# A change to a kernel

A Trainium2 kernel in raw Bass. Each change is traced through the code before it is run; then its result is given, and at the end why.

## The inputs

From the reference program:

~~~python
D_MODEL = 1024
BATCH = 1
SEQ = 512
DEPTH = 1
HEAD_DIM = 64
DSA_HEADS = 8
DIFF_HEADS = 4
DIFF_DIM = 64
IDX_HEADS = 8
IDX_DIM = 64
TOPK_MAX = 256
D_FF = 4 * D_MODEL
ROPE_THETA = 10000.0
EPS = 1e-6
Q_BLOCK = 128
NEG = -1e30
DSA_W = DSA_HEADS * HEAD_DIM
DIFF_W = DIFF_HEADS * 2 * DIFF_DIM
MIX_W = DSA_W + DIFF_W
IN_SIZES = (DSA_W, DSA_W, DSA_W,
            IDX_HEADS * IDX_DIM, IDX_DIM, IDX_HEADS,
            DIFF_W, DIFF_W, DIFF_W)
IN_COLS = int(sum(IN_SIZES))
SPLIT_POINTS = tuple(int(v) for v in np.cumsum(IN_SIZES)[:-1])
f32 = jnp.float32
N_HEADS_ATTN = 8
N_KV_HEADS = 2
HEAD_DIM_ATTN = 64
ATTN_GROUP = N_HEADS_ATTN // N_KV_HEADS
WINDOW = 128
ATTN_BLOCK = WINDOW
N_REL_BUCKETS = 32
REL_MAX_DISTANCE = 128
N_HEADS_MLSTM = 4
HEAD_DIM_MLSTM = 128
MLSTM_CHUNK = 64
CONV_WIDTH = 5
ATTN_Q_W = N_HEADS_ATTN * HEAD_DIM_ATTN
ATTN_KV_W = N_KV_HEADS * HEAD_DIM_ATTN
MLSTM_W = N_HEADS_MLSTM * HEAD_DIM_MLSTM
MLSTM_GATE_W = 2 * 2 * N_HEADS_MLSTM
def setup_inputs(seed=0):
    out = dict(first_inputs(seed))
    for name, value in second_inputs(seed + 1).items():
        if name != "x":
            out[name + "_2"] = value
    return out
def setup_inputs(seed=0):
    import zlib
    import numpy as np
    out = dict(_drawn_inputs(seed))
    spreads = {}
    factors = {'g_post_mix': 2.721,
     'g_pre_mlp': 2.857,
     'g_post_mlp': 2.903,
     'lambda_q1': 8.0,
     'norm1_g_2': 8.0,
     'attn_q_gain_2': 8.0,
     'attn_k_gain_2': 8.0,
     'attn_sink_2': 8.0,
     'rel_bias_table_2': 2.926,
     'mlstm_conv_b_2': 64.0,
     'mlstm_out_gain_2': 8.0,
     'merge_b_2': 8.0,
     'norm2_g_2': 4.714,
     'b_router_group_2': 5.27,
     'b_router_expert_2': 7.163}
    for name, (base, spread) in spreads.items():
        noise = np.random.default_rng([zlib.crc32(name.encode()), seed]).standard_normal(out[name].shape)
        drawn = base * np.exp(spread * noise) if base else spread * noise
        out[name] = __import__('jax').numpy.asarray(drawn.astype(out[name].dtype))
    for name, factor in factors.items():
        out[name] = (out[name] * factor).astype(out[name].dtype)
    return out
~~~

## The kernel

This version passes the check below. Parts that the changes do not touch are left out, as marked.

~~~python
import math
from contextlib import ExitStack
import numpy as np
import concourse.bass as bass
from concourse import mybir
F32 = mybir.dt.float32
I32 = mybir.dt.int32
ALU = mybir.AluOpType
ACT = mybir.ActivationFunctionType
AX = mybir.AxisListType
P = 128
D = 1024
SEQ = 512
NT = SEQ // P
KT = D // P
# ... lines 16 to 26 left out
DM = 128
MROWS = 36
NE, NG, EPG = 32, 4, 8
DE = 512
BLK = 96
NBLK = -(-SEQ // BLK)
N_SMALL = 26
MAXJOBS = 2 * SEQ // BLK
BLOCKS = NE + MAXJOBS
ROWS = BLOCKS * BLK
QA, KA, VA, QI, KI, WI, QD, KD, VD = 0, 512, 1024, 1536, 2048, 2112, 2120, 2632, 3144
QA2, KVA2, QM, KM, VM, OM, GM, MG = 0, 512, 768, 1280, 1792, 2304, 2816, 2832
def build(nc, io, out):
    ctx = ExitStack()
    with ctx:
        def sb(name, shape, dt=F32):
            return ctx.enter_context(nc.sbuf_tensor(name, shape, dt))
        def sem(name):
            return ctx.enter_context(nc.semaphore(name))
        ps = ctx.enter_context(nc.psum_tensor("ps", [P, 8, 512], F32))
        W = sb("W", [P, 6 * 4096])
        ring = [W[:, s * 4096:(s + 1) * 4096] for s in range(2)]
        R = W[:, 2 * 4096:]
        expert_w = [[W[:, (3 * s + j) * 4096:(3 * s + j + 1) * 4096] for j in range(3)] for s in (1, 0)]
        x = sb("x", [P, NT, D])
        hT = sb("hT", [P, KT, SEQ])
        mix = sb("mix", [P, NT, D])
        yT = sb("yT", [P, KT, SEQ])
        cbuf = sb("cbuf", [P, 8 * 516])
        stage = sb("stage", [P, 2, D])
        smb = sb("smb", [P, 4, 512])
        ptb = sb("ptb", [P, 2, 512])
        gb = sb("gb", [P, D])
        ident = sb("ident", [P, P])
        cmask = sb("cmask", [P, 512])
        fmask = sb("fmask", [P, P])
        rope = yT[:, 0:2, :]
# ... lines 64 to 126 left out
        late = 32 * BLK
# ... lines 128 to 131 left out
        br = sb("br", [P, NG + NE])
        lg = cbuf[:, 0:NT * (NG + NE)].rearrange("p (i c) -> p i c", i=NT)
        msel = cbuf[:, 256:256 + 3 * NT * NE].rearrange("p (q i e) -> p q i e", q=3, i=NT)
# ... lines 135 to 147 stand in the diff
            n = int(np.prod(shape))
            a = rcur[0]
            rcur[0] += n
            assert rcur[0] <= 1024
            v = rtw[:, a:a + n]
            names = "abc"[:len(shape)]
            if len(shape) == 1:
                return v
            return v.rearrange(f"p ({' '.join(names)}) -> p {' '.join(names)}", **dict(zip(names, shape)))
        r_place = work(8)
        r_gm, r_low, r_v1, r_v2, r_dv, r_x2 = (work(NT) for _ in range(6))
        r_gd, r_ge, r_eq4, r_hg = (work(NT, NG) for _ in range(4))
        r_e, r_e2, r_eq8, r_h1, r_h2 = (work(NT, EPG) for _ in range(5))
        r_sel = work(NT, EPG, NG)
        r_off, r_rank, r_row = work(NE), work(NT, NE), work(NT, NE)
# ... lines 163 to 178 stand in the diff
            return w[:, a:a + n].rearrange("(k p) c -> p k c", p=P)
        chunks = [cols_of(w1, a, n) for a, n in
# ... lines 181 to 215 left out
        y_done, x_ready = sem("y_done"), sem("x_ready")
# ... lines 217 to 229 left out
            sem("em_ready"))
        mb_done, nmd_done, wexp_done, qk_done, sw_done, num_done, hsum_done = (
# ... lines 232 to 247 stand in the diff
        gather = [sem(f"gather{s}") for s in range(2)]
        y_store = [sem(f"y_store{s}") for s in range(2)]
        idcol_ready, xt_done, xT_ready, gu_done, silu_done, hte_ready, down_done, ys_ready = (
            sem("idcol_ready"), sem("xt_done"), sem("xT_ready"), sem("gu_done"), sem("silu_done"),
            sem("hte_ready"), sem("down_done"), sem("ys_ready"))
        ov = {n: sem(f"over_{n}") for n in
              ("wg", "wu", "wd", "id", "gather", "xt", "xT", "gu", "silu", "hte", "down", "ys", "store", "free")}
        y_gather = [sem(f"y_gather{s}") for s in range(4)]
        add_done, out_store = sem("add_done"), sem("out_store")
        G1 = [("rope", 0, c, qiT[:, c, :]) for c in range(4)]
        G1 += [("ki", 1, 0, kiT), ("wi", 1, 0, None)]
        N_IDX_FROM = len(G1)
        for chunk, dst in ((2, qdT), (3, kdT)):
            G1 += [("rope", chunk, c, dst[:, c, :]) for c in range(4)]
        G1 += [("val", 4, i, vd[:, i, :]) for i in range(NT)]
        for chunk, dst in ((5, qaT), (6, kaT)):
            G1 += [("rope", chunk, c, dst[:, c, :]) for c in range(4)]
# ... lines 265 to 267 left out
        G2 += [("conv", b + 1, c) for c in range(4)] + [("conv", b + 2, c) for c in range(4)]
        G2 += [("vm", b + 3, i) for i in range(NT)]
# ... lines 270 to 275 stand in the diff
            cm = cmask[:, 512 - w:512]
            for h in range(4):
# ... lines 278 to 330 left out
        def _(sp):
            for i in range(NT):
                sp.dma_start(x[:, i, :], io["x"][0, i * P:(i + 1) * P, :]).then_inc(x_load[i], 16)
            def load(c, src):
                if c >= 2:
                    sp.wait_ge(*chunk_done[c - 2])
                k, n = src.shape[1], src.shape[2]
                sp.dma_start(ring_view(c, k, n), src).then_inc(ring_load[c % 2], 16)
# ... lines 339 to 344 left out
            with sp.Fori(0, 3) as it:
                for s in range(2):
                    sp.wait_ge(up_done, it * 8 + 4 * (s + 1))
# ... lines 348 to 355 left out
            for half in range(2):
# ... lines 357 to 360 left out
                sp.wait_ge(*chunk_done[c - 2])
# ... lines 362 to 368 left out
            views = [[expert_w[s][j].rearrange("p (k n) -> p k n", k=k) for j, k in enumerate((8, 8, 4))] for s in range(2)]
            source = [io[nm_].rearrange("l e (k p) n -> (l e) p k n", p=P) for nm_ in names]
            loads = (wg_load, wu_load, wd_load)
            sp.wait_ge(turn_evac, 40)
            for j in range(3):
                sp.dma_start(views[0][j], source[j][0]).then_inc(loads[j][0], 16)
            slot_free = {c % 2: chunk_done[c] for c in (C_WO2, C_WO2 + 1)}
            first = C_WO2 % 2
            for j in (first, 1 - first, 2):
                sp.wait_ge(*(slot_free[j] if j < 2 else (u_done, 8)))
                sp.dma_start(views[1][j], source[j][1]).then_inc(loads[j][1], 16)
            for i in range(NT):
                sp.wait_ge(turn_src, 4 * NORM[T_N2] + i + 1)
                sp.dma_start(h_dram[i * P:(i + 1) * P, :], stage[:, i % 2, :]).then_inc(h_store[i % 2], 16)
# ... lines 383 to 393 stand in the diff
            with sp.If(n > 0):
                with sp.Fori(0, n) as j:
                    ex = sp.value_load(jobs[0:1, bass.ds(j, 1)], min_val=0, max_val=NE - 1)
                    sp.wait_ge(ov["free"], j + 1)
                    for q, nm_ in enumerate(("wg", "wu", "wd")):
                        sp.dma_start(views[0][q], source[q][ex]).then_inc(ov[nm_], 16)
            for i in range(NT):
                sp.wait_ge(add_done, NT + i + 1)
                sp.dma_start(out[0, i * P:(i + 1) * P, :], x[:, i, :]).then_inc(out_store, 16)
            sp.wait_ge(out_store, 16 * NT)
        @block.gpsimd
        def _(pool):
            step = [0]
            def then(ins):
                step[0] += 1
                ins.then_inc(zero_ready, 1)
                pool.wait_ge(zero_ready, step[0])
            for t, v in ((ident, 0.0), (cmask, 0.0), (fmask, 0.0), (ones, 0.0)):
                then(pool.memset(t[:, :], v))
            then(pool.affine_select(out=ident[:, :], in_=ident[:, :], compare_op=ALU.not_equal, fill=1.0,
                                    base=0, pattern=[[-1, P]], channel_multiplier=1))
            then(pool.affine_select(out=cmask[:, 384:512], in_=cmask[:, 384:512], compare_op=ALU.is_ge, fill=NEG,
                                    base=0, pattern=[[-1, P]], channel_multiplier=1))
            then(pool.affine_select(out=fmask[:, :], in_=fmask[:, :], compare_op=ALU.is_ge, fill=NEG,
# ... lines 418 to 435 stand in the diff
            then(pool.memset(one_row, 1.0))
            for dr in range(2):
                then(pool.affine_select(out=selr[:, 4 * dr:4 * dr + 4, :], in_=selr[:, 4 * dr:4 * dr + 4, :],
                                        compare_op=ALU.not_equal, fill=1.0, base=-32 * dr,
                                        pattern=[[-1, 4], [0, P]], channel_multiplier=1))
            pool.memset(GL[:, :, :, :], 0.0).then_inc(const_ready, 1)
            pool.wait_ge(bline_ready, 1)
            pool.dma_start(l_dram, bline.unsqueeze(1).broadcast_to([8, P, 512])).then_inc(bline_store, 16)
            pool.wait_ge(bline_store, 16)
            skew = bass.AP(tensor=l_dram.tensor, offset=P - 1, ap=[[511, P], [P * 512, 8], [1, 3 * P]])
# ... lines 446 to 448 left out
            pool.wait_ge(u_done, 8)
            then(pool.memset(allone, 1.0))
            then(pool.memset(ltri, 0.0))
            then(pool.affine_select(out=ltri, in_=ltri, compare_op=ALU.is_ge, fill=1.0,
                                    base=0, pattern=[[-1, P]], channel_multiplier=1))
# ... lines 454 to 468 stand in the diff
                pool.wait_ge(h_store[s], 16 * (NT // 2))
            def fetch(e, s):
                pool.tensor_copy(idcol[:, s:s + 1], idsT[:, bass.ds(e, 1)]).then_inc(idcol_ready, 1)
                pool.wait_ge(idcol_ready, e + 1)
                pool.sem_inc(fetches, 1)
                pool.indirect_dma_start(out=xs[0:BLK, s, :], out_offset=None, in_=h_dram,
                                        in_offset=bass.IndirectOffsetOnAxis(ap=idcol[:, s:s + 1], axis=0)).then_inc(gather[s], 16)
            for e in range(2):
                fetch(e, e)
            with pool.Fori(0, NE // 2 - 1) as it:
                for s in range(2):
                    pool.wait_ge(xt_done, it * 2 + (s + 1))
# ... lines 481 to 483 left out
            with pool.If(n > 0):
                with pool.Fori(0, n) as j:
                    pool.tensor_copy(idcol[:, 2:3], idsT[:, bass.ds(j + NE, 1)]).then_inc(ov["id"], 1)
                    pool.wait_ge(ov["id"], j + 1)
                    pool.sem_inc(fetches, 1)
                    pool.indirect_dma_start(out=xs[0:BLK, 0, :], out_offset=None, in_=h_dram,
                                            in_offset=bass.IndirectOffsetOnAxis(ap=idcol[:, 2:3], axis=0)).then_inc(ov["gather"], 16)
                    pool.wait_ge(ov["store"], j * 16 + 16)
            for s in range(2):
# ... lines 493 to 501 stand in the diff
        def _(pe):
            free_when = {}
            def take(*banks):
                for b in banks:
# ... lines 506 to 509 left out
            def turn(n):
                for i in range(NT):
                    src = (mix if n in (T_MIX, T_BR) else None)
# ... lines 513 to 535 left out
            def group(bank, wait, value):
                take(bank)
                free_when[bank] = (wait, value)
# ... lines 539 to 541 left out
            for g, (kind, c, j, _) in enumerate(G1):
# ... lines 543 to 552 left out
                elif kind == "val":
# ... lines 554 to 556 left out
                    for k in range(KT):
                        ins = pe.matmul(ps[:, bank, :], hT[:, k, j * P:(j + 1) * P], wv[:, k, :],
                                        start=(k == 0), stop=(k == KT - 1))
                else:
                    group(bank, wi_done, 1)
                    wv = ring_view(c, KT, 72)
                    for i in range(NT):
                        for k in range(KT):
# ... lines 565 to 574 stand in the diff
                                  kiT[r:r + 64, 0:(i + 1) * P], start=True, stop=True).then_inc(idx_done, 1)
            def attention(us):
                us = list(us)
                def scores(un):
                    for c, (q, k, _) in enumerate(un["maps"]):
# ... lines 580 to 642 left out
            with pe.Fori(0, 4) as it:
                for s in range(2):
                    pe.wait_ge(ring_load[s], it * 16 + 16 * ((C_UP + s) // 2 + 1))
                    for j in range(4):
                        f = 4 * s + j
                        pe.wait_ge(up_free, it * 8 + (f + 1))
# ... lines 649 to 796 left out
            pe.wait_ge(u_done, 8)
# ... lines 798 to 808 left out
            pe.wait_ge(sel_ready, 1)
# ... lines 810 to 812 left out
                              start=(j == 0), stop=(j == i))
            for j in range(NT):
# ... lines 815 to 822 stand in the diff
                for k in range(KT):
                    ins = pe.transpose(ps[:, k // 4, (k % 4) * BLK:(k % 4 + 1) * BLK],
                                       src[:, k * P:(k + 1) * P], ident[0:BLK, 0:BLK])
                ins.then_inc(ready_sem, 1)
            wviews = [[expert_w[s][j].rearrange("p (k n) -> p k n", k=k) for j, k in enumerate((8, 8, 4))] for s in range(2)]
            def products(s, part, bank):
                for j in range(4):
                    for k in range(KT):
                        ins = pe.matmul(ps[:, bank, j * BLK:(j + 1) * BLK], wviews[s][part][:, k, j * P:(j + 1) * P],
                                        xsT[:, s, k, :], start=(k == 0), stop=(k == KT - 1))
                return ins
            def down(s, bank):
                for half in range(2):
                    for k in range(4):
                        ins = pe.matmul(ps[0:BLK, bank + half, :], hTe[:, s, k, :],
                                        wviews[s][2][:, k, half * 512:(half + 1) * 512], start=(k == 0), stop=(k == 3))
                return ins
            def expert(e, s, turns_of, first=False, last=False):
                pe.wait_ge(xT_ready, e + 1)
# ... lines 842 to 848 stand in the diff
                    t = 1 - s
                    pe.wait_ge(gather[t], (turns_of + s) * 16 + 16)
                    turn_tokens(xs[0:BLK, t, :], xt_done)
                pe.wait_ge(hte_ready, e + 1)
                pe.wait_ge(wd_load[s], turns_of * 16 + 16)
                down(s, 4 + 2 * s).then_inc(down_done, 1)
            pe.wait_ge(gather[0], 16)
            turn_tokens(xs[0:BLK, 0, :], xt_done)
            for e in range(2):
                expert(e, e, 0, first=(e == 0))
            with pe.Fori(1, NE // 2 - 1) as it:
                for s in range(2):
                    pe.wait_ge(ys_ready, it * 2 + (s - 1))
# ... lines 862 to 865 left out
            pe.wait_ge(job_ready, 1)
            pe.wait_ge(ys_ready, NE)
            n = pe.value_load(njobs[0:1, 0:1], min_val=0, max_val=MAXJOBS)
            pe.sem_inc(ov["free"], 1)
            with pe.If(n > 0):
                with pe.Fori(0, n) as j:
                    pe.wait_ge(ov["gather"], j * 16 + 16)
                    turn_tokens(xs[0:BLK, 0, :], ov["xt"])
                    pe.wait_ge(ov["xT"], j + 1)
                    pe.wait_ge(ov["wg"], j * 16 + 16)
                    products(0, 0, 2)
                    pe.wait_ge(ov["wu"], j * 16 + 16)
                    products(0, 1, 3).then_inc(ov["gu"], 1)
                    pe.wait_ge(ov["hte"], j + 1)
                    pe.wait_ge(ov["wd"], j * 16 + 16)
                    down(0, 4).then_inc(ov["down"], 1)
                    pe.wait_ge(ov["ys"], j + 1)
                    pe.sem_inc(ov["free"], 1)
        @block.scalar
        def _(act):
            steps = [0]
            def then(ins):
                steps[0] += 1
                ins.then_inc(ac, 1)
                act.wait_ge(ac, steps[0])
# ... lines 891 to 922 left out
            def norm(n, i):
# ... lines 924 to 926 left out
                else:
                    act.wait_ge(x_ready, {T_MLP: 0, T_N1: 4, T_N2: 12}[n] + i + 1)
# ... lines 929 to 950 left out
            for g, (kind, _, _, dst) in enumerate(G1):
                bank = 4 + g % 4
                if kind in ("rope", "ki"):
# ... lines 954 to 956 left out
                    for r in range(4 if kind == "rope" else 2):
# ... lines 958 to 962 left out
                        act.wait_ge(rope_done, swaps)
                        act.activation(kiT[64:128, :], kiT[0:64, :], ACT.Copy).then_inc(ki_dup, 1)
# ... lines 965 to 972 stand in the diff
                        act.activation(rbuf[:, q % 2, 0:(i + 1) * P], ps[:, q % 4, 0:(i + 1) * P], ACT.Relu
                                       ).then_inc(relu_done, 1)
            def attention(us):
                us = list(us)
# ... lines 977 to 1015 left out
            with act.Fori(0, 4) as it:
                for f in range(8):
                    act.wait_ge(up_done, it * 8 + (f + 1))
                    act.activation(smb[:, f % 4, :], ps[:, 4 + f % 4, :], ACT.Relu).then_inc(up_relu, 1)
# ... lines 1020 to 1024 left out
            def silu(c):
# ... lines 1026 to 1092 left out
            for a in range(NT + 1):
                if a < NT:
                    if a >= 2:
                        act.wait_ge(mss_done, a - 1)
                    act.activation(stage[:, a % 2, 0:512], mix[:, a, 512:1024], ACT.Square).then_inc(msq_done, 1)
                if a >= 1:
                    act.wait_ge(mss_done, a)
                    at = 16 + 4 * (a - 1)
# ... lines 1101 to 1103 left out
            for half in range(2):
                for br_ in range(2):
                    for j in range(4):
# ... lines 1107 to 1109 left out
                        if half:
                            act.wait_ge(u_done, j + 1)
                        b_ = 8 * br_ + 4 * half + j
                        act.activation(gates[:, br_, j, :], ps[:, bank, :], ACT.Sigmoid, bias=mergeb[:, b_:b_ + 1]
                                       ).then_inc(gate_sig, 1)
            for i in range(NT):
                norm(T_N2, i)
            for n in range(2):
                act.wait_ge(r_exp, n + 1)
                if n == 0:
                    act.activation(r_ge, r_gd, ACT.Exp).then_inc(r_exp_done, 1)
# ... lines 1121 to 1127 stand in the diff
                if not first:
                    act.wait_ge(y_store[s], turns_of * 16)
                act.activation(ys[0:BLK, s, :].rearrange("p (a b) -> p a b", a=2), ps[0:BLK, 4 + 2 * s:6 + 2 * s, :],
                               ACT.Copy).then_inc(ys_ready, 1)
                act.wait_ge(ys_ready, e + 1)
                act.dma_start(y_dram[bass.ds(e * BLK, BLK), :], ys[0:BLK, s, :]).then_inc(y_store[s], 16)
# ... lines 1134 to 1138 left out
            act.wait_ge(job_ready, 1)
# ... lines 1140 to 1142 left out
            with act.If(n > 0):
                with act.Fori(0, n) as j:
                    act.wait_ge(ov["gu"], j + 1)
                    act.activation(sg[:, 0, :, :].rearrange("p k t -> p (k t)"), ps[:, 2, 0:4 * BLK], ACT.Silu
                                   ).then_inc(ov["silu"], 1)
                    act.wait_ge(ov["down"], j + 1)
                    act.activation(ys[0:BLK, 0, :].rearrange("p (a b) -> p a b", a=2), ps[0:BLK, 4:6, :],
                                   ACT.Copy).then_inc(ov["ys"], 1)
                    act.wait_ge(ov["ys"], j + 1)
                    act.dma_start(y_dram[bass.ds(j * BLK + NE * BLK, BLK), :], ys[0:BLK, 0, :]).then_inc(ov["store"], 16)
                    act.wait_ge(ov["store"], j * 16 + 16)
        @block.vector
        def _(dve):
            steps = [0]
            def then(ins):
                steps[0] += 1
                ins.then_inc(dv, 1)
                dve.wait_ge(dv, steps[0])
            def bc(col_, n):
                return col_.unsqueeze(len(col_.shape)).broadcast_to(list(col_.shape) + [n])
# ... lines 1163 to 1199 left out
            def add_normed(e, n, i):
# ... lines 1201 to 1209 left out
                dve.tensor_tensor(x[:, i, :], x[:, i, :], st, ALU.add).then_inc(x_ready, 1)
# ... lines 1211 to 1235 left out
            for g, (kind, _, _, dst) in enumerate(G1):
                bank = 4 + g % 4
                if kind in ("rope", "ki"):
                    n = P if kind == "rope" else HD
                    d_ = dst if kind == "rope" else kiT[0:HD, :]
# ... lines 1241 to 1244 left out
                    dve.tensor_tensor(d_, ps[0:n, bank, :], rope[0:n, 0, :], ALU.mult)
                    then(dve.tensor_tensor(sw, sw, rope[0:n, 1, :], ALU.mult))
                    dve.tensor_tensor(d_, d_, sw, ALU.add).then_inc(rope_done, 1)
# ... lines 1248 to 1256 stand in the diff
                        if h == 0:
                            dve.tensor_scalar(row, rbuf[:, q % 2, 0:w], wi[:, i, h:h + 1], None, ALU.mult
                                              ).then_inc(comb_done, 1)
                        else:
                            dve.wait_ge(comb_done, q)
                            dve.scalar_tensor_tensor(out=row, in0=rbuf[:, q % 2, 0:w], scalar=wi[:, i, h:h + 1],
                                                     in1=row, op0=ALU.mult, op1=ALU.add).then_inc(comb_done, 1)
                        if h == 7:
                            dve.wait_ge(comb_done, q + 1)
                            then(dve.tensor_scalar(row, row, IDX_SCALE, None, ALU.mult))
# ... lines 1267 to 1273 stand in the diff
                pass
            def attention(us):
                us = list(us)
                def scores(un):
                    w = un["w"]
                    for c, (_, _, mask) in enumerate(un["maps"]):
# ... lines 1280 to 1283 left out
                        dve.tensor_tensor_reduce(smb[:, m % 4, 0:w], ps[:, m % 4, 0:w], mask, 1.0, LOWEST,
                                                 ALU.add, ALU.max, mx[:, m:m + 1]).then_inc(masked, 1)
# ... lines 1286 to 1292 left out
                def difference(un):
# ... lines 1294 to 1299 left out
                    dve.scalar_tensor_tensor(out=a_, in0=b_, scalar=den[:, m + 1:m + 2], in1=a_,
                                             op0=ALU.mult, op1=ALU.add).then_inc(diff_done, 1)
# ... lines 1302 to 1312 left out
                def diff_squares(un):
                    i = un["tile"]
                    dve.wait_ge(o_sq, i + 1)
                    dve.tensor_reduce(hss[:, 4 * i:4 * i + 4], stage[:, 0, 0:512].rearrange("p (h e) -> p h e", h=4),
                                      AX.X, ALU.add).then_inc(o_ss, 1)
                def diff_outputs(un):
# ... lines 1319 to 1321 left out
                    dve.tensor_tensor(mix[:, i, 512:1024].rearrange("p (h e) -> p h e", h=4),
                                      ps[:, bank, :].rearrange("p (h e) -> p h e", h=4),
                                      bc(hrs[:, 4 * i:4 * i + 4], P), ALU.mult).then_inc(o_evac, 1)
# ... lines 1325 to 1347 left out
            with dve.Fori(0, 4) as it:
                for f in range(8):
                    dve.wait_ge(up_relu, it * 8 + (f + 1))
                    dve.tensor_tensor(uT[:, bass.ds(it * 8 + f, 1), :], smb[:, f % 4:f % 4 + 1, :],
                                      smb[:, f % 4:f % 4 + 1, :], ALU.mult).then_inc(up_free, 1)
# ... lines 1353 to 1359 left out
            dve.tensor_tensor(bline, ps[0:8, 0, :], wmask, ALU.add).then_inc(bline_ready, 1)
# ... lines 1361 to 1436 left out
            def masked_m(r):
# ... lines 1438 to 1441 left out
                dve.tensor_tensor(nmd[:, r % 2, :, :], ps[:, 4 + r % 2, :].rearrange("p (j t) -> p j t", j=NT),
                                  tri.unsqueeze(1).broadcast_to([P, NT, P]), ALU.add).then_inc(nmd_done, 1)
# ... lines 1444 to 1451 left out
            def head_sum(r):
# ... lines 1453 to 1460 left out
                at = slice(512 + h * DM, 512 + (h + 1) * DM)
# ... lines 1462 to 1482 left out
            for a in range(NT + 1):
                if a < NT:
                    dve.wait_ge(msq_done, a + 1)
                    at = 16 + 4 * a
                    dve.tensor_reduce(hss[:, at:at + 4], stage[:, a % 2, 0:512].rearrange("p (h e) -> p h e", h=4),
                                      AX.X, ALU.add).then_inc(mss_done, 1)
                if a >= 1:
                    i = a - 1
                    at = 16 + 4 * i
# ... lines 1492 to 1494 left out
                    dve.tensor_tensor(mv, mv, bc(hrs[:, at:at + 4], DM), ALU.mult).then_inc(mnorm_done, 1)
# ... lines 1496 to 1498 left out
            for half in range(2):
                for j in range(4):
                    bo = 4 * half + j
                    dve.wait_ge(y_done, 16 + bo + 1)
                    dve.wait_ge(gate_sig, 8 * half + 4 + j + 1)
# ... lines 1504 to 1506 left out
                    dve.tensor_tensor(a_, a_, b_, ALU.add).then_inc(u_done, 1)
            for half in range(2):
                for i in range(NT):
                    dve.wait_ge(y_done, 24 + 4 * half + i + 1)
                    at = x[:, i, half * 512:(half + 1) * 512]
                    dve.tensor_tensor(at, at, ps[:, 2 * i + half, :], ALU.add).then_inc(x_ready, 1)
# ... lines 1513 to 1529 left out
            dve.tensor_tensor(r_gd, gl, bc(r_gm, NG), ALU.subtract).then_inc(r_exp, 1)
# ... lines 1531 to 1542 left out
            dve.tensor_tensor(msel[:, 2, :, :], msel[:, 0, :, :], msel[:, 1, :, :], ALU.add).then_inc(sel_ready, 1)
# ... lines 1544 to 1550 left out
            dve.wait_ge(rank_done, 1)
# ... lines 1552 to 1558 left out
            then(dve.tensor_tensor(r_ov, r_ov, iot[:, 0:NE], ALU.subtract))
            then(dve.tensor_scalar(r_ov, r_ov, float(NE - 1), float(BLK), ALU.add, ALU.mult))
            then(dve.tensor_scalar(r_off, iot[:, 0:NE], float(BLK), None, ALU.mult))
            ranks = ps[:, 5, 0:NT * NE].rearrange("p (i e) -> p i e", i=NT)
            over = msel[:, 2, :, :]
            then(dve.tensor_scalar(over, ranks, float(BLK), None, ALU.is_ge))
            then(dve.tensor_tensor(over, over, r_ov.unsqueeze(1).broadcast_to([P, NT, NE]), ALU.mult))
            then(dve.tensor_tensor(r_rank, ranks, r_off.unsqueeze(1).broadcast_to([P, NT, NE]), ALU.add))
# ... lines 1567 to 1577 stand in the diff
            then(dve.tensor_reduce(j_ex, j_le, AX.X, ALU.add))
# ... lines 1579 to 1614 stand in the diff
        "attn_q_gain_2", "attn_k_gain_2", "attn_sink_2", "rel_bias_table_2", "mlstm_conv_w_2",
        "mlstm_conv_b_2", "mlstm_gate_b_2", "mlstm_out_gain_2", "w_branch_attn_2", "w_branch_mlstm_2",
# ... lines 1617 to 1632 left out
def kernel(**inputs):
# ... lines 1634 to 1638 left out
    for name, a in {**given, **shape_constants()}.items():
        arrays[f"in_{name}"] = a
        io[name] = nc.dram_tensor(f"in_{name}", a.shape, mybir.dt.from_np(a.dtype), kind="ExternalInput").ap()
# ... lines 1642 to 1645 left out
~~~

## The check

Each version is built for the chip and then run in the instruction-level simulator with its race detector on. The run must end, and the outputs must be finite and agree with the reference within bounds. A version can fail by a data race, a semaphore race, a deadlock, NaN or inf, wrong values, a read of memory that it has not written, or a refusal by the build. The simulator fills memory that was never written with NaN and refuses most reads of bytes that still belong to an earlier tile.

## Change 1, to the kernel above

~~~diff
--- before.py
+++ after.py
@@ -135,13 +135,12 @@
         wpos = sb("wpos", [P, 2, NT])
         ipos = sb("ipos", [P, 2, NT], I32)
         tokid = sb("tokid", [P, NT])
-        iot = sb("iot", [P, 64])
+        iot = sb("iot", [P, P])
         idsT = cbuf[0:BLK, 1024:1024 + BLOCKS].bitcast(I32)
         idcol = sb("idcol", [BLK, 3], I32)
         jobs = sb("jobs", [1, MAXJOBS], I32)
         njobs = sb("njobs", [1, 1], I32)
-        iti = sb("iti", [P, 64], I32)
-        vzero = mix[0:BLOCKS, 0, 0:BLK]
+        iti = mix[:, 0, 0:P].bitcast(I32)
         rtw = ptb[:, :, :].rearrange("p a b -> p (a b)")
         rcur = [0]
         def work(*shape):
@@ -163,16 +162,20 @@
         r_ov, r_t, r_cum = work(NE), work(NE), work(NE)
         jw = smb[0:1, 3, :]
         j_ex = jw[:, 0:MAXJOBS]
+        r_rows = work(2, NT)
+        r_blk = work(2 * NT)
+        place_hot = cbuf[:, 1280:1280 + 2 * NT * BLK].rearrange("p (n r) -> p n r", n=2 * NT)
+        block_tok, from_block = (cbuf[:, a:a + 2 * NT * BLOCKS].rearrange("p (n b) -> p n b", n=2 * NT)
+                                 for a in (1280 + 2 * NT * P, 1280 + 2 * NT * (P + BLOCKS)))
         j_le = smb[0:1, 2, 0:MAXJOBS * NE].rearrange("p (j e) -> p j e", e=NE)
         xs = mix[:, 0:2, :]
         ys = mix[:, 2:4, :]
         xsT = yTw[:, 0:16 * BLK].rearrange("p (s k t) -> p s k t", s=2, k=KT)
         hTe = yTw[:, 16 * BLK:24 * BLK].rearrange("p (s k t) -> p s k t", s=2, k=4)
         sg = yTw[:, 24 * BLK:32 * BLK].rearrange("p (s k t) -> p s k t", s=2, k=4)
-        yg = hT[:, :, :].rearrange("p (a c) t -> p a (c t)", a=4)
+        yg = [hT[:, :, :].rearrange("p (a c) t -> p a (c t)", a=4), expert_w[0][0].rearrange("p (a c) -> p a c", a=4)]
         h_dram = nc.dram_tensor("h_scratch", (SEQ, D), F32, kind="Internal").ap()
         y_dram = nc.dram_tensor("y_scratch", (ROWS, D), F32, kind="Internal").ap()
-        id_dram = nc.dram_tensor("id_scratch", (ROWS, 1), F32, kind="Internal").ap()
         l_dram = nc.dram_tensor("bias_scratch", (8, P, 512), F32, kind="Internal").ap()
         w1, w2 = io["w_in"][0], io["w_in_2"][0]
         def cols_of(w, a, n):
@@ -232,16 +235,15 @@
             sem("mb_done"), sem("nmd_done"), sem("wexp_done"), sem("qk_done"), sem("sw_done"),
             sem("num_done"), sem("hsum_done"))
         msq_done, mss_done, mstd_done, mnorm_done = sem("msq_done"), sem("mss_done"), sem("mstd_done"), sem("mnorm_done")
-        gate_sig, u_done = sem("gate_sig"), sem("u_done")
+        gate_done, gate_sig, u_done = sem("gate_done"), sem("gate_sig"), sem("u_done")
         logits_done, lg_ready, r_exp, r_exp_done = (
             sem("logits_done"), sem("lg_ready"), sem("r_exp"), sem("r_exp_done"))
         h_store = [sem(f"h_store{s}") for s in range(2)]
-        sel_ready, rank_done, pos_ready, id_zero, id_scatter, y_zero = (
-            sem("sel_ready"), sem("rank_done"), sem("pos_ready"), sem("id_zero"), sem("id_scatter"), sem("y_zero"))
+        sel_ready, rank_done, slots_ready, y_zero = (
+            sem("sel_ready"), sem("rank_done"), sem("slots_ready"), sem("y_zero"))
         wr_load = sem("wr_load")
         fetches = sem("fetches")
-        id_load, idT_done, ids_ready, job_ready = (
-            sem("id_load"), sem("idT_done"), sem("ids_ready"), sem("job_ready"))
+        idT_done, ids_ready, job_ready = sem("idT_done"), sem("ids_ready"), sem("job_ready")
         wg_load = [sem(f"wg_load{s}") for s in range(2)]
         wu_load = [sem(f"wu_load{s}") for s in range(2)]
         wd_load = [sem(f"wd_load{s}") for s in range(2)]
@@ -270,6 +272,10 @@
         G2 += [("qnorm", b + 4, c) for c in range(4)] + [("knorm", b + 5, 0), ("va2", b + 5, 0)]
         G2 += [("om", b + 6, c) for c in range(4)]
         IDX = [(i, h) for i in range(1, NT) for h in range(8)]
+        def idx_part(g):
+            n = 3 * (g - N_IDX_FROM)
+            return list(enumerate(IDX))[n:n + 3] if n >= 0 else []
+        IDX_END = N_IDX_FROM + len(IDX) // 3
         units = []
         for i in range(NT):
             w = (i + 1) * P
@@ -383,11 +389,9 @@
             with sp.Fori(0, NE // 2 - 1) as it:
                 for s in range(2):
                     e = it * 2 + (2 + s)
-                    sp.wait_ge(gu_done, it * 2 + (s + 1))
-                    for j in range(2):
+                    for j, used in enumerate((gate_done, gu_done, down_done)):
+                        sp.wait_ge(used, it * 2 + (s + 1))
                         sp.dma_start(views[s][j], source[j][e]).then_inc(loads[j][s], 16)
-                    sp.wait_ge(down_done, it * 2 + (s + 1))
-                    sp.dma_start(views[s][2], source[2][e]).then_inc(loads[2][s], 16)
             sp.wait_ge(job_ready, 1)
             sp.wait_ge(down_done, NE)
             n = sp.value_load(njobs[0:1, 0:1], min_val=0, max_val=MAXJOBS)
@@ -418,18 +422,15 @@
                                     base=0, pattern=[[1, P]], channel_multiplier=-1))
             for r in range(2):
                 then(pool.memset(ones[64 * r:64 * r + 64, 64 * r:64 * r + 64], 1.0))
-            then(pool.iota(iti[:, :], pattern=[[1, 64]], base=0, channel_multiplier=0))
+            then(pool.iota(iti[:, :], pattern=[[1, P]], base=0, channel_multiplier=0))
             then(pool.tensor_copy(iot[:, :], iti[:, :]))
             then(pool.iota(iti[:, 0:NT], pattern=[[P, NT]], base=0, channel_multiplier=1))
             then(pool.tensor_copy(tokid[:, :], iti[:, 0:NT]))
-            then(pool.memset(vzero[:, :], 0.0))
-            pool.dma_start(id_dram.rearrange("(p n) o -> p (n o)", p=BLOCKS), vzero[:, :]).then_inc(id_zero, 16)
-            pool.wait_ge(id_zero, 16)
             pool.memset(gcol[:, 1, 0:4], 1.0).then_inc(const_ready, 1)
             pool.dma_start(gb[:, :], io["g_post_mix"].partition_broadcast(P).rearrange("p o d -> p (o d)")).then_inc(gb_load, 16)
+            pool.wait_ge(x_ready, 4)
             pool.dma_start(y_dram[NE * BLK:ROWS, :].rearrange("(s j) (q c) -> s (j q) c", s=BLK, c=256),
                            cmask[0:BLK, 0:256].unsqueeze(1).broadcast_to([BLK, 4 * MAXJOBS, 256])).then_inc(y_zero, 16)
-            pool.wait_ge(x_ready, 4)
             pool.dma_start(gb[:, :], io["g_post_mlp"].partition_broadcast(P).rearrange("p o d -> p (o d)")).then_inc(gb_load, 16)
             pool.wait_ge(x_ready, 8)
             then(pool.memset(yT[0:MROWS, :, :], 0.0))
@@ -454,15 +455,6 @@
             for dst, name in ((wr[:, :, 0:NG], "w_router_group_2"), (wr[:, :, NG:NG + NE], "w_router_expert_2")):
                 pool.dma_start(dst, io[name][0].rearrange("(k p) e -> p k e", p=P), allow_slow_non_contiguous=True
                                ).then_inc(wr_load, 16)
-            pool.wait_ge(id_zero, 16)
-            pool.wait_ge(pos_ready, 1)
-            for c in range(2):
-                for i in range(NT):
-                    pool.indirect_dma_start(out=id_dram, out_offset=bass.IndirectOffsetOnAxis(ap=ipos[:, c, i:i + 1], axis=0),
-                                            in_=tokid[:, i:i + 1], in_offset=None,
-                                            bounds_check=ROWS - 1).then_inc(id_scatter, 16)
-            pool.wait_ge(id_scatter, 16 * 2 * NT)
-            pool.dma_start(smb[0:BLOCKS, 0, 0:BLK], id_dram.rearrange("(r s) o -> r (s o)", r=BLOCKS)).then_inc(id_load, 16)
             pool.wait_ge(y_zero, 16)
             pool.wait_ge(ids_ready, 1)
             for s in range(2):
@@ -493,9 +485,7 @@
                 pool.wait_ge(y_store[s], 16 * (NE // 2))
             for c in range(2):
                 for i in range(NT):
-                    if c:
-                        pool.wait_ge(add_done, i + 1)
-                    pool.indirect_dma_start(out=yg[:, i, :], out_offset=None, in_=y_dram,
+                    pool.indirect_dma_start(out=yg[c][:, i, :], out_offset=None, in_=y_dram,
                                             in_offset=bass.IndirectOffsetOnAxis(ap=ipos[:, c, i:i + 1], axis=0),
                                             bounds_check=ROWS - 1).then_inc(y_gather[i], 16)
         @block.tensor
@@ -565,10 +555,10 @@
                             ins = pe.matmul(ps[:, bank, 8 * i:8 * i + 8], hT[:, k, i * P:(i + 1) * P],
                                             wv[:, k, HD:72], start=(k == 0), stop=(k == KT - 1))
                 ins.then_inc(proj_done, 1)
-                if g + 1 == N_IDX_FROM:
+                if idx_part(g):
                     pe.wait_ge(rope_done, 5)
                     pe.wait_ge(ki_dup, 1)
-                    for q, (i, h) in enumerate(IDX):
+                    for q, (i, h) in idx_part(g):
                         group(q % 4, relu_done, q + 1)
                         r = 64 * (h % 2)
                         pe.matmul(ps[:, q % 4, 0:(i + 1) * P], qiT[r:r + 64, h // 2, i * P:(i + 1) * P],
@@ -815,8 +805,11 @@
                 ins = pe.matmul(ps[:, 5, NT * NE:(NT + 1) * NE], allone, msel[:, 2, j, :],
                                 start=(j == 0), stop=(j == NT - 1))
             ins.then_inc(rank_done, 1)
-            pe.wait_ge(id_load, 16)
-            pe.transpose(ps[0:BLK, 6, 0:BLOCKS], smb[0:BLOCKS, 0, 0:BLK], ident[0:BLOCKS, 0:BLOCKS]).then_inc(idT_done, 1)
+            pe.wait_ge(slots_ready, 1)
+            for n in range(2 * NT):
+                ins = pe.matmul(ps[0:BLK, 6, 0:BLOCKS], place_hot[:, n, :], block_tok[:, n, :],
+                                start=(n == 0), stop=(n == 2 * NT - 1))
+            ins.then_inc(idT_done, 1)
             pe.wait_ge(ids_ready, 1)
             take(0, 1, 2, 3)
             def turn_tokens(src, ready_sem):
@@ -842,7 +835,7 @@
                 if not first:
                     pe.wait_ge(hte_ready, e)
                 pe.wait_ge(wg_load[s], turns_of * 16 + 16)
-                products(s, 0, 2)
+                products(s, 0, 2).then_inc(gate_done, 1)
                 pe.wait_ge(wu_load[s], turns_of * 16 + 16)
                 products(s, 1, 3).then_inc(gu_done, 1)
                 if not last:
@@ -965,8 +958,8 @@
                 elif kind == "val":
                     act.wait_ge(proj_done, g + 1)
                     act.activation(dst, ps[:, bank, :], ACT.Copy).then_inc(val_done, 1)
-                if g + 1 == N_IDX_FROM:
-                    for q, (i, h) in enumerate(IDX):
+                if idx_part(g):
+                    for q, (i, h) in idx_part(g):
                         act.wait_ge(idx_done, q + 1)
                         if q >= 2:
                             act.wait_ge(comb_done, q - 1)
@@ -1121,7 +1114,7 @@
                 else:
                     act.activation(r_x2, r_dv, ACT.Exp).then_inc(r_exp_done, 1)
             def expert(e, s, turns_of, first=False):
-                act.wait_ge(gu_done, e + 1)
+                act.wait_ge(gate_done, e + 1)
                 act.activation(sg[:, s, :, :].rearrange("p k t -> p (k t)"), ps[:, 2, 0:4 * BLK], ACT.Silu
                                ).then_inc(silu_done, 1)
                 act.wait_ge(down_done, e + 1)
@@ -1248,9 +1241,9 @@
                 elif kind == "wi":
                     dve.wait_ge(proj_done, g + 1)
                     dve.tensor_copy(wi[:, :, :], ps[:, bank, 0:32].rearrange("p (i h) -> p i h", i=NT)).then_inc(wi_done, 1)
-                if g + 1 == N_IDX_FROM:
+                if idx_part(g):
                     dve.wait_ge(wi_done, 1)
-                    for q, (i, h) in enumerate(IDX):
+                    for q, (i, h) in idx_part(g):
                         w = (i + 1) * P
                         dve.wait_ge(relu_done, q + 1)
                         row = idx_s[:, i - 1, 0:w]
@@ -1267,7 +1260,7 @@
                             diag = idx_s[:, i - 1, w - P:w]
                             then(dve.scalar_tensor_tensor(out=diag, in0=cmask[:, 384:512], scalar=LOWEST / NEG,
                                                           in1=diag, op0=ALU.mult, op1=ALU.add))
-                if g >= N_IDX_FROM and kind == "rope":
+                if g >= IDX_END:
                     for _ in range(3):
                         next(steps_left, None)
             for _ in steps_left:
@@ -1567,11 +1560,24 @@
             then(dve.tensor_tensor(r_rank, r_rank, over, ALU.add))
             for c in range(2):
                 then(dve.tensor_tensor(r_row, msel[:, c, :, :], r_rank, ALU.mult))
-                then(dve.tensor_reduce(r_low, r_row, AX.X, ALU.add))
-                ins = dve.tensor_copy(ipos[:, c, :], r_low)
-                if c == 0:
-                    then(ins)
-            ins.then_inc(pos_ready, 1)
+                then(dve.tensor_reduce(r_rows[:, c, :], r_row, AX.X, ALU.add))
+            rows8 = r_rows.rearrange("p c i -> p (c i)")
+            all_blocks = [P, 2 * NT, BLOCKS]
+            then(dve.tensor_scalar(block_tok[:, 0, :], iot[:, 0:BLOCKS], float(BLK), None, ALU.mult))
+            then(dve.tensor_tensor(from_block, bc(rows8, BLOCKS), block_tok[:, 0:1, :].broadcast_to(all_blocks), ALU.is_ge))
+            then(dve.tensor_reduce(r_blk, from_block, AX.X, ALU.add))
+            then(dve.tensor_tensor(block_tok, bc(r_blk, BLOCKS),
+                                   iot[:, 1:BLOCKS + 1].unsqueeze(1).broadcast_to(all_blocks), ALU.is_equal))
+            for c in range(2):
+                at = block_tok[:, NT * c:NT * (c + 1), :]
+                dve.tensor_tensor(at, at, bc(tokid[:, :], BLOCKS), ALU.mult)
+            then(dve.tensor_scalar(r_blk, r_blk, -1.0, float(-BLK), ALU.add, ALU.mult))
+            then(dve.tensor_tensor(r_blk, r_blk, rows8, ALU.add))
+            dve.tensor_tensor(place_hot, bc(r_blk, BLK), iot[:, 0:BLK].unsqueeze(1).broadcast_to([P, 2 * NT, BLK]),
+                              ALU.is_equal).then_inc(slots_ready, 1)
+            dve.wait_ge(idT_done, 1)
+            dve.tensor_copy(idsT[:, :], ps[0:BLK, 6, 0:BLOCKS]).then_inc(ids_ready, 1)
+            dve.tensor_copy(ipos[:, :, :], r_rows)
             then(dve.tensor_copy(njobs[:, :], r_cum[0:1, NE - 1:NE]))
             then(dve.tensor_tensor(j_le, r_cum[0:1, :].unsqueeze(1).broadcast_to([1, MAXJOBS, NE]),
                                    bc(iot[0:1, 0:MAXJOBS], NE), ALU.is_le))
@@ -1579,36 +1585,35 @@
             then(dve.tensor_scalar(j_ex, j_ex, float(NE - 1), None, ALU.min))
             then(dve.tensor_copy(jobs[:, :], j_ex))
             dve.sem_inc(job_ready, 1)
-            dve.wait_ge(idT_done, 1)
-            dve.tensor_copy(idsT[:, :], ps[0:BLK, 6, 0:BLOCKS]).then_inc(ids_ready, 1)
             def turned_tokens(s, wait, value, ready):
                 dve.wait_ge(wait, value)
                 for half in range(2):
                     ins = dve.tensor_copy(xsT[:, s, 4 * half:4 * half + 4, :],
                                           ps[:, half, 0:4 * BLK].rearrange("p (k t) -> p k t", k=4))
                 ins.then_inc(ready, 1)
-            def hidden(s, wait, value, ready):
+            def hidden(s, wait, value, ready, products_done):
                 dve.wait_ge(wait, value)
+                dve.wait_ge(products_done, value)
                 dve.tensor_tensor(hTe[:, s, :, :].rearrange("p k t -> p (k t)"), sg[:, s, :, :].rearrange("p k t -> p (k t)"),
                                   ps[:, 3, 0:4 * BLK], ALU.mult).then_inc(ready, 1)
             turned_tokens(0, xt_done, 1, xT_ready)
             with dve.Fori(0, NE // 2 - 1) as it:
                 for s in range(2):
                     e = it * 2 + s
-                    hidden(s, silu_done, e + 1, hte_ready)
+                    hidden(s, silu_done, e + 1, hte_ready, gu_done)
                     turned_tokens(1 - s, xt_done, e + 2, xT_ready)
-            hidden(0, silu_done, NE - 1, hte_ready)
+            hidden(0, silu_done, NE - 1, hte_ready, gu_done)
             turned_tokens(1, xt_done, NE, xT_ready)
-            hidden(1, silu_done, NE, hte_ready)
+            hidden(1, silu_done, NE, hte_ready, gu_done)
             n = dve.value_load(njobs[0:1, 0:1], min_val=0, max_val=MAXJOBS)
             with dve.If(n > 0):
                 with dve.Fori(0, n) as j:
                     turned_tokens(0, ov["xt"], j + 1, ov["xT"])
-                    hidden(0, ov["silu"], j + 1, ov["hte"])
+                    hidden(0, ov["silu"], j + 1, ov["hte"], ov["gu"])
             for c in range(2):
                 for i in range(NT):
                     dve.wait_ge(y_gather[i], 16 * (c + 1))
-                    dve.scalar_tensor_tensor(out=x[:, i, :], in0=yg[:, i, :], scalar=wpos[:, c, i:i + 1],
+                    dve.scalar_tensor_tensor(out=x[:, i, :], in0=yg[c][:, i, :], scalar=wpos[:, c, i:i + 1],
                                              in1=x[:, i, :], op0=ALU.mult, op1=ALU.add).then_inc(add_done, 1)
 _INS = ["x", "w_in", "w_out", "w_up", "w_down", "g_pre_mix", "g_post_mix", "g_pre_mlp", "g_post_mlp",
         "g_diff_sub", "lambda_q1", "lambda_k1", "lambda_q2", "lambda_k2", "norm1_g_2", "w_in_2",
~~~

### Trace

1. The diff, in order.
- `iot` grows to [P,128]. `iti` becomes `mix[:, 0, 0:P]`, and `vzero` goes.
- `r_rows` and `r_blk` join `ptb`. `place_hot`, `block_tok` and `from_block` join `cbuf`.
- `yg` becomes two buffers, `hT` and `expert_w[0][0]`. `id_dram` goes.
- Semaphores: `gate_done` and `slots_ready` are new; `pos_ready`, `id_zero`, `id_scatter` and `id_load` go.
- `idx_part` and `IDX_END` spread the 24 index products over G1 entries (pe, act, dve).
- sp reloads the expert weights on `gate_done`, `gu_done` and `down_done`.
- pool: iota width, the place of the `y_zero` DMA, no id scatter, and the final gathers without the `add_done` wait.
- pe: matmuls into bank 6 replace the transpose, and `gate_done` is added.
- act: Silu waits on `gate_done`.
- dve: slot arithmetic, `idsT` copied before the jobs, `hidden` with a second wait, and reads of `yg[c]`.

2. Sizes. MAXJOBS = 1024//96 = 10, BLOCKS = 42, ROWS = 4032. `place_hot` is columns 1280 to 2048, `block_tok` 2304 to 2640, `from_block` 2640 to 2976, all inside 4128. They miss `lg` (0 to 144), `msel` (256 to 640) and `idsT` (1024 to 1066). Visible `work` columns are 8+24+64+160+128+288+96+16 = 784, under 1024. Other residents of `cbuf` are in left-out lines.

3. Is `iti` in `mix` safe? Only pool touches it, each step through `then`, before the `const_ready` increment on `gcol`. `vzero` sat at the same place until the same point. Nothing printed writes `mix` earlier.

4. Slot arithmetic, for row 100.
- `block_tok[:, 0, :]` holds 96b, and `from_block` is 1 for b = 0 and 1, so `r_blk` = 2. It equals `iot[:, 1:43]` at b = 1.
- (2-1)*(-96)+100 = 4, so `place_hot` marks slot 4.
- The matmul contracts 128 partitions with lhsT [128,96] and rhs [128,42], giving [96,42] in bank 6. It starts on n = 0 and stops on n = 7. Empty slots give 0, a valid token.
- The unsemaphored multiplies by `tokid` precede two `then` steps before `slots_ready`.
This closes.

5. Does bank 6 collide? dve reads it after `idT_done`. pe's next write there is `down(1, 6)`, after `pe.wait_ge(ids_ready, 1)`, which sits on the dve copy. dve's reads of `ranks` in bank 5 come before `slots_ready`. No collision is found.

6. Who orders `ipos`, now that `pos_ready` is gone? The copy precedes the `njobs` step and later `dv` waits, then `job_ready`. A pool wait that covers it would be in lines 481-483, which are left out. Independently, pool consumes `ipos` only after `y_store[s]` reaches 256, long after. The visible lines show no fault.

7. Index interleave. N_IDX_FROM = 6, and 24/3 = 8 parts, so g = 6 takes q 0-2, g = 7 takes q 3-5, g = 13 takes q 21-23, and g = 14 takes none. IDX_END = 14.
- pe at g = 7 waits for `relu_done` 1 before q = 4 reuses bank 0; act supplies that at g = 6.
- act's q = 2 needs `comb_done` 1, from dve's q = 0 at g = 6. dve's rope at g = 6 needs only the earlier projection and swap.
- At g = 13, q = 23 needs `relu_done` 20, supplied by q = 19 at g = 12.
No cycle. Projection banks 4-7 stay apart from index banks 0-3. Whether `qdT` shares bytes with `qiT` stands in left-out lines. The top-k steps begin at g = 14, after the last row is finished.

8. Expert pipeline. Silu(e) reads bank 2 after `gate_done` e+1, while pe writes bank 3, a different bank. pe's bank 2 write for e+1 waits on `hte_ready` e+1, which follows `silu_done` e+1. `hidden` now waits on `gu_done` too, so bank 3 is complete. `sg[s]` is rewritten only after `hte_ready` e, so hidden(e-2) is over. For it = 0, s = 0, sp reloads `wg` after `gate_done` 1, `wu` after `gu_done` 1, `wd` after `down_done` 1; each product is past its use. For it = 14, s = 1, the awaited value is 30 and e = 31. This closes.

9. Is `expert_w[0][0]` free for `yg[1]`? Pool waits for both `y_store[s]` at 256, and each store follows `ys_ready`, `down_done` and hence the gate products. With overflow jobs it waits `ov["store"]` after each one, and sp loads exactly n sets. The last reader is done before the gather, so the reuse is safe.

10. The final gathers. Pool now issues all eight without a wait: c = 0, i = 0 to 3, then c = 1, i = 0 to 3. Both gathers for i carry `.then_inc(y_gather[i], 16)`. dve runs `dve.wait_ge(y_gather[i], 16 * (c + 1))`: at c = 0, i = 0 it waits for 16, and at c = 1 for 32.
Can the 16 be reached by the wrong increments? Before, `pool.wait_ge(add_done, i + 1)` held the second gather until dve had passed the first wait. With that line removed, gather (0,0) and gather (1,0) can be in flight together. The Trainium skill's DMA page says a DMA's 16 is up to 16 separate engine completions, that two in-flight DMAs sharing a semaphore let the wait pass before the first has landed, and that one queue does not order completions. So 10 increments from (0,0) and 6 from (1,0) meet the wait, with `yg[0][:, 0, :]` partly unwritten. The four semaphores separate i, not c. No printed line orders the second gather after the first wait.

11. Other shared DMA semaphores, for contrast: `gather[s]` is refilled after `xt_done`, which pe raises after its wait on it, and `wg_load` after `gate_done`. Each is serialised; `y_gather` alone lost its serialising wait.

12. The same removal also touches `x[:, i, :]`. The c = 1 add reads what the c = 0 add wrote four dve instructions earlier, formerly ordered through `add_done`, pool and the gather. Now no wait covers it. The VectorE page asks for a semaphore on such a read, though it measured one intervening op as enough. This spot is met later than step 10.

13. Forecast. The arithmetic, bank use and weight reload hold on the printed lines. The first fault is the wait for 16 on `y_gather[0]`, which increments from two unordered gathers can meet: a semaphore race, structural on every schedule. The `x` read-after-write and possible stale `yg[0]` data rank after it.

Verdict before the run: it fails with a semaphore race (chance of passing: 10 in 100).

### Result

The version failed with a semaphore race.

~~~text
SemaphoreRace: DVE (I-7116) waits for semaphore $237 y_gather0 >= 16, which can be met by Pool (I-433) (incremented it to 16) and also by Pool (I-445) (incremented it to 32): on hardware the wait may pass after either.
~~~

## Trying a fix

Step 10 found this: I-7116 is the c = 0 wait for 16 on `y_gather0`; I-433 and I-445 are its two gathers, c = 0 and c = 1. The second needs another semaphore. Step 12's `x` dependence needs an explicit `add_done` wait.

~~~diff
--- before.py
+++ after.py
@@ -255,5 +255,5 @@
         ov = {n: sem(f"over_{n}") for n in
               ("wg", "wu", "wd", "id", "gather", "xt", "xT", "gu", "silu", "hte", "down", "ys", "store", "free")}
-        y_gather = [sem(f"y_gather{s}") for s in range(4)]
+        y_gather = [sem(f"y_gather{s}") for s in range(NT + 1)]
         add_done, out_store = sem("add_done"), sem("out_store")
         G1 = [("rope", 0, c, qiT[:, c, :]) for c in range(4)]
@@ -488,5 +488,5 @@
                     pool.indirect_dma_start(out=yg[c][:, i, :], out_offset=None, in_=y_dram,
                                             in_offset=bass.IndirectOffsetOnAxis(ap=ipos[:, c, i:i + 1], axis=0),
-                                            bounds_check=ROWS - 1).then_inc(y_gather[i], 16)
+                                            bounds_check=ROWS - 1).then_inc(y_gather[NT if c else i], 16)
         @block.tensor
         def _(pe):
@@ -1613,5 +1613,7 @@
             for c in range(2):
                 for i in range(NT):
-                    dve.wait_ge(y_gather[i], 16 * (c + 1))
+                    dve.wait_ge(y_gather[NT if c else i], 16 * NT if c else 16)
+                    if c:
+                        dve.wait_ge(add_done, i + 1)
                     dve.scalar_tensor_tensor(out=x[:, i, :], in0=yg[c][:, i, :], scalar=wpos[:, c, i:i + 1],
                                              in1=x[:, i, :], op0=ALU.mult, op1=ALU.add).then_inc(add_done, 1)
~~~

Each c = 0 semaphore now has one gather and a wait for 16; the fifth has four gathers and a wait for all 64, so no partial count can pass. The `add_done` wait restores the order of the two adds on `x`. One semaphore is added where change 1 removed four and added two, so the total stays below the passing version's. The main risk is a hidden fault, such as the order of `ipos`, which likely rests on left-out lines. Chance of passing: 86 in 100.

The patched version passed the check.

The run confirms that no wait of the patched version draws a complaint in the simulator; it was not run on a chip. The patch cures the fault and keeps all eight gathers issued back to back. It orders more than needed: the first c = 1 add waits for 64, so for three gathers that it does not read. The `add_done` wait was not tested alone. A separate semaphore was not the only remedy: on the same semaphore the c = 1 gather is also safe when it is ordered after the wait for 16, or after the increments of the c = 0 gather.

## Why change 1 failed

The rule comes from the message and from the Trainium skill's DMA page: two in-flight DMAs on one semaphore can fill 16 from a mix of engine completions, measured on trn2 as stale reads. A chip can therefore read `yg[0][:, i, :]` before it has landed.

In the kernel before the change, `pool.wait_ge(add_done, i + 1)` let the second gather start only after DVE had passed the first wait and added.

The trace in hindsight. Step 10 decided it. Recounted and holding: 784 `work` columns, `cbuf` use up to 2976 of 4128, index parts at g = 6 to 13, the value 30 awaited for e = 31, and 256 for `y_store[s]`.

Step 12's unwaited `x` read is real in the code, and the patched version waits on `add_done` there; whether the checker would report it was not run. Step 3's precedent covers `iti` only in part: `vzero` was `mix[0:BLOCKS, 0, 0:BLK]`, 42 partitions by 96 columns, and `iti` takes 128 by 128. Steps 2, 6 and 7 left parts to unprinted lines. The patched version keeps the rest of the change, so those doubts close for the simulator, not for a chip.

To carry over. When a change drops the wait that spaced DMAs on one semaphore, here because their destination was double-buffered, check that no wait for part of that semaphore's count can be met by another DMA now in flight, and what else the dropped wait ordered.
